# A change to a kernel

A Trainium2 kernel in raw Bass. Each change is traced through the code before it is run; then its result is given, and at the end why.

## The inputs

From the reference program:

~~~python
D_MODEL = 2048
BATCH = 1
SEQ = 256
DEPTH = 1
DEC_BATCH = 8
DEC_SEQ = 4
PAST_LEN = 1024
PAGE_SIZE = 128
HEAD_DIM = 128
A_GROUPS = ((128, 1), (512, 4), (2048, 16))
A_HPG = 2
A_HEADS = A_HPG * len(A_GROUPS)
A_QBLK = 128
B_HEADS = 4
B_BLOCK = 256
B_TOPK = 3
B_QBLK = 128
C_CHUNK = 128
C_GROUPS = 4
C_GROUP_DIM = 128
C_WIDTH = C_GROUPS * C_GROUP_DIM
D_WINDOWS = (2, 4, 8, 16)
D_GROUP_DIM = 128
D_WIDTH = len(D_WINDOWS) * D_GROUP_DIM
D_STATE = max(D_WINDOWS) - 1
D_FF = 5632
CONV_W = 3
REL_BUCKETS = 32
REL_MAX_EXACT = 16
REL_MAX_DIST = 2048
N_BIAS_HEADS = A_HEADS + B_HEADS
N_BRANCH = 4
EPS = 1e-6
NEG = -1e30
A_W = A_HEADS * HEAD_DIM
A_OUT = A_HPG * HEAD_DIM
B_W = B_HEADS * HEAD_DIM
OFF_AQ = 0
OFF_AK = OFF_AQ + A_W
OFF_AV = OFF_AK + A_W
OFF_BQ = OFF_AV + A_W
OFF_BK = OFF_BQ + B_W
OFF_BV = OFF_BK + B_W
OFF_C = OFF_BV + B_W
OFF_D = OFF_C + 2 * C_WIDTH
OFF_G = OFF_D + D_WIDTH
N_IN = OFF_G + N_BRANCH * D_MODEL
~~~

The reference program's inputs, by name, type and shape:

~~~text
x_prompt: float32 [1, 256, 2048]
x_sample: float32 [8, 4, 2048]
cache_win0: float32 [1, 8, 128, 2, 2, 128]
cache_win1: float32 [1, 8, 512, 2, 2, 128]
cache_win2: float32 [1, 8, 1024, 2, 2, 128]
cache_k: float32 [1, 80, 128, 4, 128]
cache_v: float32 [1, 80, 128, 4, 128]
page_table: int32 [8, 8]
state_pool: float32 [1, 8, 15, 512]
state_conv: float32 [1, 8, 2, 11264]
rel_bias_table: float32 [32, 10]
norm_mix_pre: float32 [1, 2048]
w_in: float32 [1, 2048, 13568]
c_ln_g: float32 [1, 512]
c_ws: float32 [1, 4, 128, 128]
c_bs: float32 [1, 4, 128]
d_w: float32 [1, 4, 128, 128]
d_scale: float32 [1, 512]
p_a: float32 [1, 256, 2048]
p_b: float32 [1, 512, 2048]
p_c: float32 [1, 512, 2048]
p_d: float32 [1, 512, 2048]
w_o: float32 [1, 2048, 2048]
norm_mix_post: float32 [1, 2048]
norm_ffn_pre: float32 [1, 2048]
w_up: float32 [1, 2048, 11264]
conv_w: float32 [1, 3, 11264]
conv_b: float32 [1, 11264]
w_down: float32 [1, 5632, 2048]
norm_ffn_post: float32 [1, 2048]
~~~

## The kernel

This version passes the check below. Parts that the changes do not touch are left out, as marked.

~~~python
from contextlib import ExitStack
import numpy as np
import concourse.bass as bass
from concourse import mybir
F32 = mybir.dt.float32
F32R = mybir.dt.float32r
I32 = mybir.dt.int32
ALU = mybir.AluOpType
ACT = mybir.ActivationFunctionType
AX = mybir.AxisListType
P = 128
D_MODEL, KC = 2048, 16
NP_TOK, NB, NT = 256, 8, 4
NS = NB * NT
TOK = NP_TOK + NS
A_HEADS, B_HEADS, HPG = 6, 4, 2
N_HEADS = A_HEADS + B_HEADS
PAST, NPG = 1024, 8
# ... lines 19 to 37 left out
N_GATE, N_PROJ, SLOTS = 64, 16, 7
# ... lines 39 to 48 left out
        self.sem, self.known, self.key = sem, known, key
# ... lines 50 to 60 left out
    def at(self, name, i=None, back=0):
        n, loop = self.known.get((self.key, name), (1, None))
        if loop is None:
            return n
        per = self.known.get((self.key, "per", loop), 0)
        n -= back * per
        assert n >= 0, (self.key, name)
        return n if i is None else i * per + n
# ... lines 69 to 105 left out
def build(nc, known, d, o, ctx):
# ... lines 107 to 111 left out
    R_Z = R_XN + 2 * KC * CH
# ... lines 113 to 115 left out
    R_VTOK = R_M + N_O * CH
# ... lines 117 to 119 left out
    def sb(name, shape, dt, at):
        return nc.alloc_sbuf_tensor_at(name, shape, dt, offset=at)
    small = [R_SMALL]
    def keep(name, shape, dt=F32):
        n = 4
        for s in shape[1:]:
            n *= s
        at = small[0]
        small[0] += (n + 31) // 32 * 32
        return sb(name, shape, dt, at)
# ... lines 130 to 161 left out
    k_half = sb("k_half", [P, 4, 512], F32, R_Z)
    w1 = sb("w1", [P, 4, 512], F32, R_Z + 8192)
    w0 = sb("w0", [P, 512], F32, R_Z + 16384)
    kt_2 = sb("kt_2", [P, HPG, 2, P], F32, R_Z + 18432)
    v_half = sb("v_half", [P, 4, 512], F32, R_Z + 20736)
# ... lines 167 to 174 left out
    w2 = sb("w2", [P, 2, 512], F32, R_VTOK + 15872)
# ... lines 176 to 202 left out
    z_own = keep("z_own", [P, 30, NS])
# ... lines 204 to 206 left out
    pages = keep("pages", [1, NB * NPG], I32)
# ... lines 208 to 235 left out
    def view(t, n_part, off, dims):
        a = t[:]
        return bass.AP(a.tensor, a.offset + off, [[a.ap[0][0], n_part]] + dims)
# ... lines 239 to 241 left out
    pool = Count(sem("pool_done"), known, "pool")
    landed = {k: sem(f"landed_{k}") for k in
              ["prow", "nrow", "tab", "tab2", "oh_prompt", "x", "u", "x_saved", "hist", "ws", "dw", "small", "pages",
# ... lines 245 to 248 left out
    k_landed, v_landed = sem("k_landed"), sem("v_landed")
    win_landed = [sem(f"win{g}_landed") for g in range(3)]
# ... lines 251 to 256 left out
    keys_turned, scored = sem("keys_turned"), sem("scored")
# ... lines 258 to 279 left out
    NU = len(units)
    NA = NU - 2 * B_HEADS
    def room(k):
        if k < NA:
            return 3 * (k % 2), 768 * (k % 2), k % 3, 6 * 512
        return (k - NA) % 6, 256 * (k % 3), k % 3, (6 + k % 2) * 512
    def ahead(k):
        return min(k + (2 if k >= NA - 1 else 1), NU - 1)
# ... lines 288 to 296 left out
    def _(sp):
        sp.dma_start(x_nat[0:NS, 2, :], d["x_sample"].rearrange("n t c -> (n t) c")).then_inc(landed["x"], 16)
# ... lines 299 to 302 left out
        for name, dst, src in (
# ... lines 304 to 306 left out
                ("nrow", nrow[48:64, :], d["norm_ffn_post"][0].rearrange("(c p) -> c p", p=P)),
                ("nrow", nrow[64:68, :], d["c_ln_g"][0].rearrange("(c p) -> c p", p=P)),
                ("nrow", nrow[68:72, :], d["d_scale"][0].rearrange("(c p) -> c p", p=P)),
                ("tab", tab[0:32, :], d["rel_bias_table"])):
            sp.dma_start(dst, src).then_inc(landed[name], 16)
        def load(no, src):
            u, _, slot, _ = no
            if not isinstance(u, int) or u >= N_RAW:
                need = u - (N_RAW - 1)
                if not isinstance(need, int):
                    need = sp.snap(sp.to_reg(need))
                    sp.wait_ge(landed["x"], 16)
                sp.wait_ge(lo_ready, need)
            sp.dma_start(w_raw[slot][:, 0:src.shape[1], 0:src.shape[2]], src).then_inc(w_landed[slot], 16)
        def rows(w, r0, k, c0, n=UNIT_COLS):
            return w[bass.ds(r0, k * P), bass.ds(c0, n)].rearrange("(k p) c -> p k c", p=P)
        w_in, w_up, w_down = d["w_in"][0], d["w_up"][0], d["w_down"][0]
        def mix_group(i, h, g):
            for j in range(4):
                load(unit_no(4, 8, i, 4 * h + j), rows(w_in, j * 512, SEG, g * UNIT_COLS))
        for j in range(4):
            load(unit_no(0, 8, 0, j), rows(w_in, j * 512, SEG, 0))
        for name, dst, src in (
                ("tab2", tab2[0:32, :], d["rel_bias_table"]),
                ("tab2", tab2[32:64, :], d["rel_bias_table"]),
                ("prow", prow[:, 0:3, :], d["conv_w"][0].rearrange("w (c p) -> c w p", p=P)),
                ("prow", prow[:, 3, :], d["conv_b"][0].rearrange("(c p) -> c p", p=P)),
                ("oh_prompt", oh_prompt[:, :, :], d["c_prompt"].rearrange("b (g i) -> b g i", g=4)),
                ("pages", pages[:, :], d["page_table"].rearrange("n q -> (n q)").rearrange("(a m) -> a m", a=1)),
                ("small", bs[:, :, :], d["c_bs"]),
                ("small", ramp[:, :], d["c_ramp"].to_broadcast([P, 64])),
                ("small", spread[:, :], d["c_spread"]),
                ("small", same[:, :], d["c_same"]),
                ("small", rank[:, :], d["c_rank"])):
            sp.dma_start(dst, src).then_inc(landed[name], 16)
        with sp.Fori(0, 4) as i:
            for h in range(2):
                mix_group(i, h, i * 2 + (1 + h))
        for s in range(4):
            sp.wait_ge(u_stored[s], 16 * len(range(s, N_HEADS, 4)))
        sp.dma_start(U[:, :, :], bass.AP(u_dram.ap().tensor, P - 1, [[383, P], [P * 384, N_HEADS], [1, 256]]))\
            .then_inc(landed["u"], 16)
        for j in range(4):
            load(unit_no(36, 8, 0, j), rows(w_in, j * 512, SEG, 9 * UNIT_COLS))
        for j in range(4):
            load(unit_no(40, 8, 0, j), rows(w_in, j * 512, SEG, 10 * UNIT_COLS, 256))
        def store(dst, src):
            n_stored[0] += 16
            sp.dma_start(dst, src).then_inc(stored, 16)
        for m in range(2):
            sp.wait_ge(act.sem, act.at(("k_tok", m)))
            sp.wait_ge(dve.sem, dve.at(("v_tok", m)))
            for g in range(3):
                if g == 0 and m == 0:
                    continue
                t0 = 0 if g == 0 else m * P
                dst = o[2 + g][0, 0, t0:t0 + P]
                store(dst[:, 0].rearrange("p h e -> p (h e)"), k_tok[:, m, 256 * g:256 * g + 256])
                store(dst[:, 1].rearrange("p h e -> p (h e)"), v_tok[:, m, 256 * g:256 * g + 256])
            store(o[5][0, 0, m * P:m * P + P].rearrange("p h e -> p (h e)"), k_tok[:, m, 768:1280])
            store(o[6][0, 0, m * P:m * P + P].rearrange("p h e -> p (h e)"), v_tok[:, m, 768:1280])
        sp.wait_ge(act.sem, act.at(("k_tok", 2)))
        sp.wait_ge(dve.sem, dve.at(("v_tok", 2)))
        for g in range(3):
            L = WIN_LEN[g] + (NT if g == 2 else 0)
            dst = o[9 + g][0]
            for kv_i, src in ((0, k_tok[0:NS, 2, 256 * g:256 * g + 256]), (1, v_own[:, 256 * g:256 * g + 256])):
                for n in range(NB):
                    store(dst[n, L - NT:L, kv_i].rearrange("t h e -> t (h e)"), src[NT * n:NT * n + NT, :])
        store(o[12][0].rearrange("n t h e -> (n t) (h e)"), k_tok[0:NS, 2, 768:1280])
        store(o[13][0].rearrange("n t h e -> (n t) (h e)"), v_own[:, 768:1280])
        sp.wait_ge(dve.sem, dve.at(("vc", 2)))
        store(o[14][0].rearrange("n t c -> (n t) c"), vc_tok[0:NS, 2, :])
        sp.wait_ge(act.sem, act.at("xd_own"))
        store(o[7][0, 0], xd_rows[0:HIST, 0, :])
        for n in range(NB):
            store(o[15][0, n, HIST - NT:HIST], xd_rows[NT * n:NT * n + NT, 1, :])
        store(o[15][0, :, 0:HIST - NT], d["state_pool"][0, :, NT:HIST])
        n_stored[1] = n_stored[0]
        sp.wait_ge(stored, n_stored[0])
# ... lines 387 to 420 stand in the diff
                load(unit_no(U_MIX, 16, 0, v), rows(w_in, j * 512, SEG, i * UNIT_COLS + (OFF_G + b * D_MODEL)))
            elif v < N_GATE + N_PROJ:
                i, b = (v - N_GATE) // 4, v % 4
                load(unit_no(U_MIX, 16, 0, v), rows(d["p_" + "abcd"[b]][0], 0, P_CHUNKS[b], i * UNIT_COLS))
        def sig_load(p):
            if p >= 4:
# ... lines 427 to 459 stand in the diff
        sp.wait_ge(unit_done, U_PROJ)
        sp.wait_ge(sig_saved, 16 * N_PROJ)
        for p in range(4):
            sig_load(p)
        for p in range(N_PROJ):
            gate_load(N_GATE + p + 4)
            if p + 4 < N_PROJ:
                sig_load(p + 4)
        with sp.Fori(0, 2) as i:
            for g in range(2):
                for j in range(4):
                    load(unit_no(U_GATE, 8, i, 4 * g + j), rows(d["w_o"][0], j * 512, SEG, i * 1024 + g * UNIT_COLS))
        def up(i):
            for v in range(2):
                for j in range(4):
                    load(ffn_unit(i, 4 * v + j), rows(w_up, j * 512, SEG, i * UNIT_COLS + v * D_FF))
        def down(i):
            for j in range(4):
                load(ffn_unit(i, 8 + j if not (isinstance(i, int) and i == 11) else j),
                     rows(w_down, i * 512 - 512, SEG, j * UNIT_COLS))
        up(0)
        up(1)
        down(1)
        with sp.Fori(2, 11) as i:
            up(i)
            down(i)
        down(11)
        sp.wait_ge(act.sem, act.at("tail_rows"))
        for c in range(7):
            nk = 13 if c < 2 * FC - 84 else 12
            r = c * TAIL
            for t, rows_out in ((0, o[8][0, 0]), (2, o[16][0].rearrange("n t c -> (n t) c"))):
                k = rows_out.shape[0]
                dst = bass.AP(rows_out.tensor, rows_out.offset + c * P, [[2 * D_FF, k], [7 * P, nk], [1, P]])
                store(dst, tail_rows[r + t:r + t + k, 0:nk, :])
        for m in range(3):
            sp.wait_ge(act.sem, act.at(("y", m)))
            sp.wait_ge(dve.sem, dve.at(("y", m)))
            if m < 2:
                store(o[0][0, m * P:m * P + P], y_nat[:, m, :])
            else:
                store(o[1].rearrange("n t c -> (n t) c"), y_nat[0:NS, 2, :])
        sp.wait_ge(stored, n_stored[0])
        sp.wait_ge(copied, 16 * NB * len(WINDOW_PIECES))
    @block.gpsimd
    def _(e):
        e.memset(ident[:, :], 0.0).then_inc(pool.sem, pool.step("ident0"))
        e.memset(ones[:, :], 1.0).then_inc(pool.sem, pool.step("ones"))
        e.wait_ge(pool.sem, pool.at("ident0"))
        e.affine_select(out=ident[:, :], in_=ident[:, :], compare_op=ALU.not_equal, fill=1.0, base=0,
                        pattern=[[-1, P]], channel_multiplier=1).then_inc(pool.sem, pool.step("ident"))
        e.wait_ge(pool.sem, pool.at("ident"))
        e.memset(tab[32:33, :], NEG).then_inc(pool.sem, pool.step("tab_neg"))
        e.wait_ge(pool.sem, pool.at("tab_neg"))
        e.memset(tab2[64:65, :], NEG).then_inc(pool.sem, pool.step("tab2_neg"))
        e.wait_ge(pool.sem, pool.at("tab2_neg"))
        e.memset(tab_a[:, :, :], 0.0).then_inc(pool.sem, pool.step("tab_a0"))
        e.memset(tab_b[:, :, :], 0.0).then_inc(pool.sem, pool.step("tab_b0"))
        e.wait_ge(lo_ready, U_MIX)
        e.wait_ge(z_copied, 11)
        e.memset(xe_a[:, :, 0:HIST], 0.0).then_inc(pool.sem, pool.step("xe0"))
        e.tensor_copy(xe_a[:, :, HIST:XS], Z[:, X_D:N_MIX, 0:NP_TOK]).then_inc(pool.sem, pool.step("xe1"))
        for c in range(4):
            e.tensor_copy(view(xe_a, P, c * XE + XS + HIST, [[HIST + NT, NB], [1, NT]]),
                          view(Z, P, (X_D + c) * TOK + NP_TOK, [[NT, NB], [1, NT]]))\
                .then_inc(pool.sem, pool.step(("xe2", c)))
        e.wait_ge(pool.sem, pool.at(("xe2", 3)))
        e.wait_ge(dve.sem, dve.at("xe_hist"))
        e.tensor_tensor(xe_b[:, :, 1:XE], xe_a[:, :, 1:XE], xe_a[:, :, 0:XE - 1], ALU.add)\
            .then_inc(pool.sem, pool.step("s2"))
        e.wait_ge(pool.sem, pool.at("s2"))
        e.tensor_tensor(xe_a[:, 1:4, 3:XE], xe_b[:, 1:4, 3:XE], xe_b[:, 1:4, 1:XE - 2], ALU.add)\
            .then_inc(pool.sem, pool.step("s4"))
        e.wait_ge(pool.sem, pool.at("s4"))
        e.tensor_tensor(xe_b[:, 2:4, 7:XE], xe_a[:, 2:4, 7:XE], xe_a[:, 2:4, 3:XE - 4], ALU.add)\
            .then_inc(pool.sem, pool.step("s8"))
        e.wait_ge(pool.sem, pool.at("s8"))
        e.tensor_tensor(xe_a[:, 3, 15:XE], xe_b[:, 3, 15:XE], xe_b[:, 3, 7:XE - 8], ALU.add)\
            .then_inc(pool.sem, pool.step("s16"))
        e.wait_ge(act.sem, act.at("ws_T"))
        e.affine_select(out=ws_T[:, :, :], in_=ws_T[:, :, :], compare_op=ALU.is_ge, fill=0.0, base=0,
                        pattern=[[0, 4], [1, P]], channel_multiplier=-1).then_inc(pool.sem, pool.step("ws_T"))
        e.tensor_copy(z_own[:, Q_A:V_A, :], Z[:, Q_A:V_A, NP_TOK:TOK]).then_inc(pool.sem, pool.step("z_own0"))
        e.tensor_copy(view(z_own, P, V_A * NS, [[3 * NS, HPG], [NS, 3], [1, NS]]),
                      view(Z, P, V_A * TOK + NP_TOK, [[TOK, HPG], [2 * TOK, 3], [1, NS]]))\
            .then_inc(pool.sem, pool.step("z_own1"))
        e.tensor_copy(z_own[:, Q_B:V_B, :], Z[:, Q_B:V_B, NP_TOK:TOK]).then_inc(pool.sem, pool.step("z_own"))
# ... lines 547 to 571 stand in the diff
            e.tensor_tensor(x1[:, 4 * q:4 * q + 4, :], x1[:, 4 * q:4 * q + 4, :], m_T[:, 4 * q:4 * q + 4, :],
                            ALU.add).then_inc(pool.sem, pool.step(("x1", q)))
        e.wait_ge(dve.sem, dve.at("hist_c"))
        e.wait_ge(dve.sem, dve.at(("ffn_pre", "lo", 3)))
        for s in range(2):
            e.memset(H[s][:, :, 0:2], 0.0).then_inc(pool.sem, pool.step(("H0", s)))
        with e.Fori(0, 11) as i:
            e.wait_ge(conv_step, i * 24)
            for s in range(2):
                for k in range(2):
                    e.tensor_copy(view(H[s], P, HS + k, [[HW, 4], [NT + 2, NB]]),
                                  view(hist_c, P, i * 64 + (FC * s * 16 + k), [[16, 4], [2, NB]]))\
                        .then_inc(hist_put, 1)
            for s in range(2):
                e.wait_ge(h_copied, i * 4 + (2 * s + 2))
                e.tensor_copy(view(tails, P, i * (4 * TAIL) + FC * s * TAIL, [[TAIL, 4], [1, 2]]),
                              H[s][:, :, NP_TOK:HS]).then_inc(tails_put, 1)
                for k in range(2):
                    e.tensor_copy(view(tails, P, i * (4 * TAIL) + (FC * s * TAIL + 2 + k), [[TAIL, 4], [2, NB]]),
                                  view(H[s], P, HS + NT + k, [[HW, 4], [NT + 2, NB]])).then_inc(tails_put, 1)
        for q in (0, 2):
            e.wait_ge(dve.sem, dve.at(("ffn_post", "w", 4 * q + 3)))
            e.tensor_tensor(m_T[:, 4 * q:4 * q + 4, :], m_T[:, 4 * q:4 * q + 4, :], x1[:, 4 * q:4 * q + 4, :],
                            ALU.add).then_inc(pool.sem, pool.step(("yf", q)))
    @block.scalar
    def _(e):
        def hi(no, k=SEG, n=UNIT_COLS):
            u, r, slot, s = no
            e.wait_ge(w_landed[slot], r * 16 + 16)
            if not isinstance(u, int) or u >= N_SPLIT:
                e.wait_ge(unit_done, u - 1)
            e.activation(w_hi[s][:, 0:k, 0:n], w_raw[slot][:, 0:k, 0:n], ACT.Copy).then_inc(hi_ready, 1)
        def squares(tag, src, sq, q, ready):
            for s, v in ready:
                e.wait_ge(s, v)
            e.activation(sq[:, q], src[:, 4 * q:4 * q + 4, :], ACT.Square).then_inc(act.sem, act.step((tag, "sq", q)))
        def root(tag):
            e.wait_ge(dve.sem, dve.at((tag, "var")))
            e.activation(stat[:, 1, :], stat[:, 0, :], ACT.Sqrt).then_inc(act.sem, act.step((tag, "sd")))
        def norm_hi(tag, src, q):
            e.wait_ge(dve.sem, dve.at((tag, "w", 4 * q + 3)))
            e.activation(xn_hi[:, 4 * q:4 * q + 4, :], src[:, 4 * q:4 * q + 4, :], ACT.Copy)\
                .then_inc(act.sem, act.step((tag, "hi", q)))
        for c in range(1, KC, 2):
            e.wait_ge(pe.sem, pe.at(("xT", c)))
            e.activation(x_T[:, c, :], ps[:, 5, 0:TOK], ACT.Copy).then_inc(act.sem, act.step(("x_T", c)))
        e.wait_ge(dve.sem, dve.at(("x_T", KC - 2)))
        e.wait_ge(act.sem, act.at(("x_T", KC - 1)))
        e.dma_start(x_dram.ap(), x_T[:, :, :]).then_inc(landed["x_saved"], 16)
        for q in range(4):
            squares("mix_pre", x_T, sq_a, q, [])
        hi(unit_no(0, 8, 0, 0))
        root("mix_pre")
        hi(unit_no(0, 8, 0, 1))
        def bias_rows(h0, h1):
            for h in range(h0, h1):
                e.wait_ge(pe.sem, pe.at(("urow", h)))
                if h >= 4:
                    e.wait_ge(u_stored[h % 4], 16 * (h // 4))
                e.activation(urow[:, h % 4, :], ps[:, 4 + h % 3, 0:384], ACT.Copy)\
                    .then_inc(act.sem, act.step(("urow", h)))
            for h in range(h0, h1):
                e.wait_ge(act.sem, act.at(("urow", h)))
                e.dma_start(u_dram.ap()[h], urow[:, h % 4, :]).then_inc(u_stored[h % 4], 16)
        bias_rows(0, 2)
        norm_hi("mix_pre", xw, 0)
        bias_rows(2, 3)
        for q in range(1, 4):
            norm_hi("mix_pre", xw, q)
        bias_rows(3, 6)
        def z_out(g, side, n, done):
            e.wait_ge(unit_done, done)
            e.activation(Z[:, bass.ds(g * 4, n), :], ps[:, 4 * side:4 * side + n, 0:TOK], ACT.Copy).then_inc(z_copied, 1)
        hi(unit_no(0, 8, 0, 2))
        bias_rows(6, 9)
        hi(unit_no(0, 8, 0, 3))
        bias_rows(9, N_HEADS)
        with e.Fori(0, 4) as i:
            for h in range(2):
                for j in range(4):
# ... lines 652 to 661 left out
        e.dma_start(ws_nat[:, :, :], d["c_ws"][0].rearrange("g t s -> t g s")).then_inc(landed["ws"], 16)
        e.wait_ge(lo_ready, U_MIX)
        e.dma_start(dw[:, :, :], d["d_w"][0].rearrange("g c e -> c g e")).then_inc(landed["dw"], 16)
        e.dma_start(hist_rows[:, :], d["state_pool"][0].rearrange("n j c -> (n j) c")).then_inc(landed["hist"], 16)
# ... lines 666 to 682 left out
        e.wait_ge(landed["x_saved"], 16)
# ... lines 684 to 688 left out
        def prompt_out(k):
            groups, oc, m = units[k]
            e.wait_ge(pe.sem, pe.at(("PV", k)))
            e.activation(O[:, oc, m * P:m * P + P], ps[:, room(k)[0], 384:512], ACT.Copy)\
# ... lines 693 to 700 left out
        for k, (groups, oc, m) in enumerate(units):
# ... lines 702 to 705 left out
            if k >= NA - 1 and k + 1 < NU:
# ... lines 707 to 710 left out
            if k < NA - 1:
# ... lines 712 to 715 left out
        def gate_hi(v):
            if v < N_GATE + N_PROJ:
                hi(unit_no(U_MIX, 16, 0, v), k=SEG if v < N_GATE else P_CHUNKS[v % 4])
            elif v < N_GATE + N_PROJ + 2:
# ... lines 720 to 725 left out
        def even_keys(n, q):
            e.wait_ge(keys_turned, 8 * n + q + 1)
# ... lines 728 to 742 left out
        def out_a(n):
            e.wait_ge(pe.sem, pe.at(("pv_a", n)))
# ... lines 745 to 747 left out
        def out_b(n):
            e.wait_ge(pe.sem, pe.at(("pv_b", n)))
# ... lines 750 to 766 left out
        for v in range(N_GATE):
            n, t = v // SLOTS, v % SLOTS
# ... lines 769 to 807 left out
        e.dma_start(x1[:, :, :], x_dram.ap()).then_inc(landed["x_back"], 16)
        for c in range(8):
            rows_in = d["state_conv"][0].rearrange("n t c -> (n t) c")
            e.dma_start(crow[16 * c:16 * c + 16, :, :],
                        bass.AP(rows_in.tensor, rows_in.offset + c * P, [[2 * D_FF, 16], [8 * P, 11], [1, P]]))\
                .then_inc(landed["crow"], 16)
# ... lines 814 to 842 left out
        def window_copy(i, piece):
            if not isinstance(i, int):
# ... lines 845 to 848 left out
                def flat(a, at):
                    a = a.rearrange("l n r v h e -> (l n) (r v h e)")
                    return a[bass.ds(i - 3, 1), at:at + size].rearrange("a (p x) -> p (a x)", p=rows)
# ... lines 852 to 909 left out
    def _(e):
# ... lines 911 to 946 left out
        e.wait_ge(landed["tab"], 16)
# ... lines 948 to 959 left out
        e.wait_ge(landed["tab2"], 32)
# ... lines 961 to 983 left out
        e.wait_ge(landed["x_saved"], 16)
# ... lines 985 to 1016 left out
        for m in range(3):
            e.wait_ge(pe.sem, pe.at(("mix", m)))
            t0, n = m * P, P if m < 2 else NS
            e.tensor_tensor(O[:, 6:10, t0:t0 + n], view(ps, P, (3 + m) * 512, [[n, 4], [1, n]]),
                            Z[:, U_C:V_C, t0:t0 + n], ALU.mult).then_inc(dve.sem, dve.step(("oc", m)))
# ... lines 1022 to 1036 left out
        def logits(k):
            groups, oc, m = units[k]
# ... lines 1039 to 1041 left out
            e.wait_ge(pe.sem, pe.at(("S", k)))
            if k >= 2:
                e.wait_ge(pe.sem, pe.at(("PT", k - 2 if k < NA else max(NA - 2, k - 3))))
# ... lines 1045 to 1051 left out
        def normalise(k):
            groups, oc, m = units[k]
# ... lines 1054 to 1060 left out
        e.wait_ge(landed["u"], 16)
# ... lines 1062 to 1066 left out
        def gate_lo(v):
            if v < N_GATE + N_PROJ:
                lo(unit_no(U_MIX, 16, 0, v), k=SEG if v < N_GATE else P_CHUNKS[v % 4])
            elif v < N_GATE + N_PROJ + 2:
# ... lines 1071 to 1084 left out
        def odd_keys(n, q):
            e.wait_ge(keys_turned, 8 * n + q + 1)
# ... lines 1087 to 1109 left out
        def logits_b(n, half):
            e.wait_ge(scored, 2 * n + half + 1)
            if n and half == 0:
                e.wait_ge(pe.sem, pe.at(("ptb", n - 1)))
            e.tensor_reduce(col[:, 6 + 2 * half:8 + 2 * half], view(ps, P, 2 * 512, [[BLOCK_KEYS, 2], [1, BLOCK_KEYS]]),
                            AX.X, ALU.add).then_inc(dve.sem, dve.step(("blocks", n)))
            e.scalar_tensor_tensor(out=L_b[:, 512 * half:512 * half + 512], in0=ps[:, 2, :], scalar=SCALE,
                                   in1=bias_b[:, 512 * half:512 * half + 512], op0=ALU.mult, op1=ALU.add)\
                .then_inc(dve.sem, dve.step(("L_b0" if half == 0 else "L_b1", n)))
# ... lines 1119 to 1145 left out
        for v in range(N_GATE):
            n, t = v // SLOTS, v % SLOTS
# ... lines 1148 to 1211 left out
        e.wait_ge(landed["x_back"], 16)
# ... lines 1213 to 1324 left out
    def _(e):
# ... lines 1326 to 1346 left out
        e.wait_ge(landed["x"], 16)
# ... lines 1348 to 1363 left out
        e.wait_ge(landed["nrow"], 16 * 6)
# ... lines 1365 to 1367 left out
        e.wait_ge(landed["prow"], 32)
# ... lines 1369 to 1372 left out
        e.wait_ge(landed["oh_prompt"], 16)
# ... lines 1374 to 1411 left out
        e.wait_ge(landed["ws"], 16)
# ... lines 1413 to 1421 left out
        e.wait_ge(landed["hist"], 16)
# ... lines 1423 to 1433 left out
        e.wait_ge(landed["small"], 16 * 5)
# ... lines 1435 to 1450 left out
        e.wait_ge(landed["dw"], 16)
# ... lines 1452 to 1455 left out
        def logits(k):
            groups, oc, m = units[k]
            if k >= 2:
                e.wait_ge(act.sem, act.at(("O", k - 2 if k < NA else max(NA - 2, k - 4))))
# ... lines 1460 to 1462 left out
            mm.then_inc(pe.sem, pe.step(("S", k)))
        e.wait_ge(act.sem, act.at(("od", 3)))
        e.wait_ge(dve.sem, dve.at(("oc", 2)))
        logits(0)
        for k, (groups, oc, m) in enumerate(units):
# ... lines 1468 to 1472 left out
            if k:
                e.wait_ge(act.sem, act.at(("pt", k - 1 if k < NA else max(NA - 1, k - 2))))
# ... lines 1475 to 1505 left out
        for h in range(HPG):
            mm = turn(ps[0:96, 3, h * P:h * P + P], view(z_own, P, (V_A + 3 * h) * NS, [[1, 96]]), P)
# ... lines 1508 to 1510 left out
        def turn_keys(n, q):
            half, h = q // 4, q % 4
            if h == 0:
                e.wait_ge(k_landed, 64 * (2 * n + half) + 64)
            if q >= 2:
                e.wait_ge(keys_odd if q % 2 else keys_even, 4 * n + q // 2)
            elif n:
                k = dve if q % 2 else act
                e.wait_ge(k.sem, k.at(("kt_a", q + 2, n - 1)))
            for r in range(4):
                mm = turn(ps[:, q % 2, r * P:r * P + P], k_half[:, r, h * P:h * P + P], P)
            mm.then_inc(keys_turned, 1)
        def scores(n, half):
            e.wait_ge(keys_even, 4 * n + 2 * half + 2)
            e.wait_ge(keys_odd, 4 * n + 2 * half + 2)
            if half:
# ... lines 1527 to 1565 left out
        def values_b(n, half):
            e.wait_ge(act.sem, act.at(("pt_b", n)) if half == 0 else act.at(("oa", n)))
            if half == 0:
                e.wait_ge(act.sem, act.at(("E_a", n)))
            e.wait_ge(v_landed, 64 * (2 * n + half) + 64)
            for pg in range(4 * half, 4 + 5 * half):
                for h in range(B_HEADS):
                    v = v_half[:, pg % 4, h * P:h * P + P] if pg < 8 else v_own[:, 768 + h * P:768 + h * P + P]
                    mm = e.matmul(ps[32 * h:32 * h + 32, 3, 0:P], pt_b[0:P if pg < 8 else NS, pg, h, :], v,
                                  start=pg == 0, stop=pg == 8, skip_group_check=True)
            mm.then_inc(pe.sem, pe.step(("pv_b" if half else "pv_b0", n)))
        def values_a(n):
            e.wait_ge(dve.sem, dve.at(("pt_a", n)))
            for t in range(NT):
                e.matmul(ps[32 * t:32 * t + 32, 3, 128:384], pt_a[:, 0, t, :], w0[:, 256:512],
                         start=False, stop=False, skip_group_check=True)
            for t in range(NT):
                e.matmul(ps[32 * t:32 * t + 32, 3, 128:384], pt_a[:, 1, t, :], w1[:, t, 256:512],
                         start=False, stop=False, skip_group_check=True)
            for t in range(NT):
                a, b = t // 2, t % 2
                e.matmul(ps[32 * t:32 * t + 32, 3, 128:384], pt_a[64 * a:64 * a + 64, 2, t, :],
                         w2[64 * a:64 * a + 64, b, 256:512], start=False, stop=False, skip_group_check=True)
# ... lines 1589 to 1591 left out
            mm.then_inc(pe.sem, pe.step(("pv_a", n)))
# ... lines 1593 to 1599 left out
        def near_keys(n):
            e.wait_ge(win_landed[1], 64 * n + 64)
            for h in range(HPG):
                e.wait_ge(keys_odd if h else keys_even, 4 * n + 4)
                for r in range(4):
                    mm = turn(ps[:, h, r * P:r * P + P], w1[:, r, h * P:h * P + P], P)
                mm.then_inc(pe.sem, pe.step(("kTa", h, n)))
        def own_b(n):
# ... lines 1608 to 1611 left out
            for h in range(B_HEADS):
                mm = e.matmul(ps[32 * h:32 * h + 32, 3, 448:448 + NS], qs_b[:, h, :], z_own[:, K_B + h, :],
                              start=True, stop=True, skip_group_check=True)
            mm.then_inc(pe.sem, pe.step(("own_b", n)))
        def far_keys(n):
            e.wait_ge(win_landed[2], 64 * n + 64)
            e.wait_ge(act.sem, act.at(("kt_a", 0, n)))
            for h in range(HPG):
                for b in range(2):
                    mm = turn(ps[:, 0, (2 * h + b) * P:(2 * h + b) * P + P], w2[:, b, h * P:h * P + P], P)
            mm.then_inc(pe.sem, pe.step(("kTa", 2, n)))
            e.wait_ge(win_landed[0], 16 * n + 16)
            e.wait_ge(dve.sem, dve.at(("kt_a", 1, n)))
            for h in range(HPG):
                mm = turn(ps[:, 1, h * P:h * P + P], w0[:, h * P:h * P + P], P)
            mm.then_inc(pe.sem, pe.step(("kTa", 3, n)))
        def own_a(n):
            e.wait_ge(q_put, 3 * n + 3)
            e.wait_ge(dve.sem, dve.at(("L_b", n)))
            for g in range(3):
                for h in range(HPG):
                    for t in range(NT):
                        e.matmul(ps[32 * t:32 * t + 32, 3, 320 + 32 * g:352 + 32 * g], qs_a[:, g, h, t, :],
                                 z_own[:, K_A + 2 * g + h, :], start=h == 0, stop=h == 1, skip_group_check=True)
        e.wait_ge(act.sem, act.at(("bias_b", 1)))
        e.wait_ge(dve.sem, dve.at("bias_own_b"))
        for v in range(N_GATE):
            n, t = v // SLOTS, v % SLOTS
# ... lines 1640 to 1702 left out
        e.wait_ge(landed["crow"], 16 * 8)
# ... lines 1704 to 1757 left out
_INS = ["x_prompt", "x_sample", "cache_win0", "cache_win1", "cache_win2", "cache_k", "cache_v", "page_table",
# ... lines 1759 to 1765 left out
def kernel(**inputs):
# ... lines 1767 to 1771 left out
    for _ in range(2):
        nc = bacc.Bacc("TRN2", target_bir_lowering=False, num_devices=1, dynamic_dma_scratch_size=2048)
        d = {n: nc.dram_tensor(f"in_{n}", a.shape, mybir.dt.from_np(a.dtype), kind="ExternalInput").ap()
# ... lines 1775 to 1780 left out
~~~

## The check

Each version is built for the chip and then run in the instruction-level simulator with its race detector on. The run must end, and the outputs must be finite and agree with the reference within bounds. A version can fail by a data race, a semaphore race, a deadlock, NaN or inf, wrong values, a read of memory that it has not written, or a refusal by the build. The simulator fills memory that was never written with NaN and refuses most reads of bytes that still belong to an earlier tile.

## Change 1, to the kernel above

~~~diff
--- before.py
+++ after.py
@@ -387,34 +387,6 @@
         sp.wait_ge(pe.sem, pe.at(("dy", 3)))
         for row, dst, n in ((0, 0, 32), (0, 32, 32), (32, 64, 1)):
             sp.dma_start(oh_sample[dst:dst + n, :], d["c_sample"][row:row + n, :]).then_inc(landed["oh_sample"], 16)
-        def page_loads(n, cache, half, dst, landed_at):
-            for q in range(4):
-                page = sp.value_load(pages[0:1, n * NPG + 4 * half + q:n * NPG + 4 * half + q + 1], min_val=0,
-                                     max_val=cache.shape[0] - 1)
-                sp.dma_start(dst[:, q:q + 1, :], cache[bass.ds(page, 1)].rearrange("a p h e -> p a (h e)"))\
-                    .then_inc(landed_at, 16)
-        def key_loads(n, half):
-            if n or half:
-                sp.wait_ge(keys_turned, 8 * n + 4 * half)
-            page_loads(n, d["cache_k"][0], half, k_half, k_landed)
-        def value_loads(n, half):
-            if half:
-                sp.wait_ge(pe.sem, pe.at(("pv_b0", n)))
-            elif n:
-                sp.wait_ge(pe.sem, pe.at(("pv_b", n - 1)))
-            page_loads(n, d["cache_v"][0], half, v_half, v_landed)
-        def near_loads(n):
-            if n:
-                sp.wait_ge(pe.sem, pe.at(("pv_a", n - 1)))
-            rows1 = d["cache_win1"][0, n].rearrange("(p r) v h e -> p r (v h e)", r=4)
-            for r in range(4):
-                sp.dma_start(w1[:, r, :], rows1[:, r, :]).then_inc(win_landed[1], 16)
-            sp.dma_start(w0[:, :], d["cache_win0"][0, n].rearrange("p v h e -> p (v h e)")).then_inc(win_landed[0], 16)
-        def far_loads(n):
-            rows2 = d["cache_win2"][0, n].rearrange("(p r) v h e -> p r (v h e)", r=16)
-            for r in range(4):
-                a, b = r // 2, r % 2
-                sp.dma_start(w2[64 * a:64 * a + 64, b, :], rows2[:, r, :]).then_inc(win_landed[2], 16)
         def gate_load(v):
             if v < N_GATE:
                 i, b, j = v // 16, v // 4 % 4, v % 4
@@ -427,33 +399,14 @@
                 sp.wait_ge(p_used, p - 3)
             sp.dma_start(sig_back[p % 4][:, :, :], sig_dram.ap()[p]).then_inc(sig_landed[p % 4], 16)
         sp.wait_ge(pe.sem, pe.at(("S", NA - 1)))
-        sp.wait_ge(dve.sem, dve.at(("oc", 2)))
-        sp.wait_ge(pool.sem, pool.at("z_own"))
-        sp.wait_ge(landed["pages"], 16)
         gate_load(0)
-        key_loads(0, 0)
-        near_loads(0)
         sp.wait_ge(pe.sem, pe.at(("PV", NU - 1)))
         sp.wait_ge(dve.sem, dve.at(("P", NU - 1)))
         sp.wait_ge(pe.sem, pe.at("bias"))
         for v in range(1, 4):
             gate_load(v)
-        far_loads(0)
-        value_loads(0, 0)
         for v in range(N_GATE):
             gate_load(v + 4)
-            n, t = v // SLOTS, v % SLOTS
-            if n < NB and t == 1:
-                key_loads(n, 1)
-            if 0 < n <= NB and t == 2:
-                value_loads(n - 1, 1)
-            if 0 < n < NB and t == 3:
-                near_loads(n)
-                far_loads(n)
-            if n + 1 < NB and t == 4:
-                key_loads(n + 1, 0)
-            if 0 < n < NB and t == 4:
-                value_loads(n, 0)
             if v % 4 == 3:
                 sp.wait_ge(sig_ready, v // 4 + 1)
                 sp.dma_start(sig_dram.ap()[v // 4], sig[:, :, :]).then_inc(sig_saved, 16)
@@ -547,25 +500,79 @@
         e.wait_ge(landed["oh_sample"], 48)
         e.tensor_copy(oh_r[:, 0:R_CAUSAL], oh_sample[:, 0:R_CAUSAL]).then_inc(pool.sem, pool.step("oh_r0"))
         e.tensor_copy(oh_r[:, R_CAUSAL:OH_R], oh_sample[:, S_CAUSAL:S_SELF]).then_inc(pool.sem, pool.step("oh_r"))
+        def page_loads(n, cache, half, dst, landed_at):
+            for q in range(4):
+                page = e.value_load(pages[0:1, n * NPG + 4 * half + q:n * NPG + 4 * half + q + 1], min_val=0,
+                                     max_val=cache.shape[0] - 1)
+                e.dma_start(dst[:, q:q + 1, :], cache[bass.ds(page, 1)].rearrange("a p h e -> p a (h e)"))\
+                    .then_inc(landed_at, 16)
+        def key_loads(n, half):
+            if n or half:
+                e.wait_ge(keys_turned, 8 * n + 4 * half)
+            page_loads(n, d["cache_k"][0], half, k_half, k_landed)
+        def value_loads(n, half):
+            if half:
+                e.wait_ge(pe.sem, pe.at(("pv_b0", n)))
+            elif n:
+                e.wait_ge(pe.sem, pe.at(("pv_b", n - 1)))
+            page_loads(n, d["cache_v"][0], half, v_half, v_landed)
+        def near_loads(n):
+            if n:
+                e.wait_ge(pe.sem, pe.at(("pv_a", n - 1)))
+            rows1 = d["cache_win1"][0, n].rearrange("(p r) v h e -> p r (v h e)", r=4)
+            for r in range(4):
+                e.dma_start(w1[:, r, :], rows1[:, r, :]).then_inc(win_landed[1], 16)
+            e.dma_start(w0[:, :], d["cache_win0"][0, n].rearrange("p v h e -> p (v h e)")).then_inc(win_landed[0], 16)
+        def far_loads(n):
+            rows2 = d["cache_win2"][0, n].rearrange("(p r) v h e -> p r (v h e)", r=16)
+            for r in range(4):
+                a, b = r // 2, r % 2
+                e.dma_start(w2[64 * a:64 * a + 64, b, :], rows2[:, r, :]).then_inc(win_landed[2], 16)
+        def first_loads():
+            key_loads(0, 0)
+            near_loads(0)
         e.memset(qs_b[:, :, :], 0.0).then_inc(pool.sem, pool.step("qb0"))
         e.wait_ge(stored, n_stored[1])
         e.memset(pt_a[:, :, :, :], 0.0).then_inc(pool.sem, pool.step("pt_a0"))
+        e.wait_ge(pe.sem, pe.at(("S", NA - 1)))
+        e.wait_ge(dve.sem, dve.at(("oc", 2)))
+        e.wait_ge(landed["pages"], 16)
+        e.wait_ge(pool.sem, pool.at("z_own"))
+        first_loads()
         e.wait_ge(pe.sem, pe.at(("PV", NU - 1)))
         e.memset(pt_b[:, :, :, :], 0.0).then_inc(pool.sem, pool.step("pt_b0"))
         e.memset(qs_a[:, :, :, :, :], 0.0).then_inc(pool.sem, pool.step("qa0"))
         e.wait_ge(pool.sem, pool.at("qa0"))
-        def sample_queries(n):
+        def queries_b(n):
             if n:
                 e.wait_ge(pe.sem, pe.at(("own_b", n - 1)))
             e.tensor_copy(qs_b[:, :, 0:NT], view(z_own, P, n * NT + Q_B * NS, [[NS, B_HEADS], [1, NT]]))\
                 .then_inc(q_put, 1)
+        def queries_a(n):
             if n:
                 e.wait_ge(pe.sem, pe.at(("s_a", n - 1)))
             for h in range(HPG):
                 e.tensor_copy(view(qs_a, P, 128 * h + h, [[256, 3], [32, NT]]),
                               view(z_own, P, n * NT + (Q_A + h) * NS, [[2 * NS, 3], [1, NT]])).then_inc(q_put, 1)
+        queries_b(0)
+        queries_a(0)
+        far_loads(0)
+        value_loads(0, 0)
         for n in range(NB):
-            sample_queries(n)
+            if n:
+                queries_a(n)
+            key_loads(n, 1)
+            if n:
+                value_loads(n - 1, 1)
+                near_loads(n)
+                far_loads(n)
+            if n + 1 < NB:
+                key_loads(n + 1, 0)
+            if n:
+                value_loads(n, 0)
+            if n + 1 < NB:
+                queries_b(n + 1)
+        value_loads(NB - 1, 1)
         e.wait_ge(landed["x_back"], 16)
         for q in (0, 2):
             e.wait_ge(dve.sem, dve.at(("mix_post", "w", 4 * q + 3)))
~~~

### Trace

1. Hunks in order.
 - Hunk 1 removes `page_loads`, `key_loads`, `value_loads`, `near_loads` and `far_loads` from the SP block. They touch `k_half`, `v_half`, `w0`, `w1`, `w2`, `pages`, `k_landed`, `v_landed` and `win_landed`.
 - Hunk 2 removes three SP waits (`oc` 2, `z_own`, `landed["pages"]`) and every call of those helpers. SP keeps the gate loads and the `sig` stores.
 - Hunk 3 puts the helpers in the gpsimd block and adds waits for `S` NA-1, `oc` 2, `pages` and `z_own`. It also splits `sample_queries` into `queries_b` and `queries_a` and writes one loop over n.

2. Operands. The moved DMAs run HBM to SBUF with no transpose, and every printed tile is F32. If the caches are fp32 there is no cast either, and the Trainium skill's DMA page lets GpSimd issue casts anyway. GpSimd touches no PSUM here. `e.value_load` reads `pages`, which SP loads with `.then_inc(landed[name], 16)`, and Pool now has `e.wait_ge(landed["pages"], 16)` before `first_loads()`. The names `n_stored`, `k_half` and `pages` belong to the outer function or to `build`, so they resolve.

3. Does the Pool queue have descriptor room? The build sets `dynamic_dma_scratch_size=2048`. The DMA page of the Trainium skill gives 9 read and 9 write descriptors per engine for a 128-partition transfer. It puts each ring on 16 partitions. If 2048 is bytes per partition, a whole ring region holds 16 × 2048 / 16 = 2048 descriptors, or 128 per engine. One w1 row slice is 2048 bytes per partition, far less than that limit in descriptor count. Pool could issue 4 key loads, 4 near loads and 1 w0 load, then 4 far and 4 value loads: 17 × 9 = 153 per engine if none drained. They drain without waiting on semaphores, and the later eight wait for `PV`. Whether the builder splits the scratch differently is not shown, so this remains a residual risk, not a finding.

4. Are the first key and near loads ordered after the old readers of Z? By its printed offsets, `k_half` is bytes 0 to 8192 from R_Z, `w1` runs to 16384 and `w0` to 18432. One Z chunk is 288 × 4 = 1152 bytes, so these cover chunks 0 to 15. Pool waits for `S` NA-1 and `oc` 2. The `z_own` copies are Pool's own, and `e.wait_ge(pool.sem, pool.at("z_own"))` stands before `first_loads()`. The three waits removed from SP therefore reappear on the queue that needs them.

5. Does SP's `gate_load(0)` lose an order? It writes a `w_raw` slot, guarded by `sp.wait_ge(lo_ready, need)`. PE waits for `dve.at(("oc", 2))` before `logits(0)`, so the retained `S` NA-1 wait still implies `oc` 2. `z_own` is not implied, but those copies read Z and write `z_own`. The placement of `w_raw` is left out.

6. Are `far_loads(0)` and `value_loads(0, 0)` ordered? SP used to wait for `PV` NU-1, `P` NU-1 and `bias`. Pool waits only for `PV` NU-1. `P` leads to the transpose, then to `pt`, then to `PV`, so that part follows from the chain, with the middle lines partly left out. `v_half` starts at 20736 = 18 × 1152 and ends at 28928, inside Z, whose B chunks are read until the last `S`; the last `PV` covers them. `oh_r` is written earlier than that, while those B chunks are still live, so it would not sit under `v_half`. `w2` is R_VTOK + 15872, 4096 bytes. Its old contents may be token rows, and `e.wait_ge(stored, n_stored[1])` covers stores. Whether a bias operand lies there is in omitted lines. The bias wait on SP also precedes `gate_load(1)`, which remains behind it, so it may belong to that load alone.

7. Query counts. Old increments for n=0 were 1 (b), then 2 and 3 (a). The new code gives `queries_b(0)` = 1 and `queries_a(0)` = 3. At the end of trip 0, `queries_b(1)` gives 4, and trip 1 starts with `queries_a(1)`, giving 6. For n=7, b gives 22 and a gives 24. `own_a` waits `3 * n + 3`, which is 24 at n=7. Each meaning is kept.

8. Loads on trip 0: `key_loads(0,1)` waits `keys_turned` 4, then `key_loads(1,0)` waits 8, then `queries_b(1)` waits `own_b(0)`. Trip 3: `queries_a(3)` waits `s_a` 2, keys half 1 waits 28, values (2,1) wait `pv_b0` 2, near waits `pv_a` 2, far follows, keys (4,0) wait 32, values (3,0) wait `pv_b` 2, and b waits `own_b` 3. Trip 7 skips keys 8 and `queries_b(8)`, then `value_loads(7, 1)` follows. `k_landed` reaches 64 per half, 1024 in all, matching `64 * (2 * n + half) + 64`. The old t order 1, 2, 3, 4 gave the same sequence, including value (7,1).

9. Can Pool and PE form a circle? The new coupling is that `queries_a(n)` waits for `s_a` n-1 ahead of `key_loads(n,1)`. This would hang if PE issued `turn_keys(n,4)` before `s_a` n-1. The PE schedule is left out. `values_b(n-1,0)` waits for `E_a` n-1, and its `pv_b0` frees the second value half, formerly issued at t=2 of n. The far keys also precede `turn_keys(n,0)` through `kt_a`. That points to `s_a` n-1 lying early, before the second key half. The other new coupling is `queries_b(n+1)` behind `pv_b` n-1 and `keys_turned` 8n+8. Both belong to trip n, before `scores` of n+1, so no cycle appears in what is printed.

10. Is any load's landing weaker than before? Each load uses the same semaphore, and each reuse waits for PE, which itself waited for all 64 or 16. Far loads carry no wait, but `near_loads(n)` ahead on the same queue waited `pv_a` n-1, whose matmuls read `w2`. Pool issue follows that wait. The DMA page's rule about sharing a semaphore among DMAs is met because PE waits for the full total of each group.

11. Weighing. No printed line breaks. The riskiest new access is `far_loads(0)` into `w2` without the `bias` wait, closed as far as printed by `e.wait_ge(pe.sem, pe.at(("PV", NU - 1)))` and the `stored` wait. Behind it come the unseen PE order around `s_a` and the small descriptor scratch. The forecast is a pass.

Verdict before the run: it passes the check (chance of passing: 73 in 100).

### Result

The version passed the check. It also gave the right result on a Trainium2 chip.

## Why change 1 passed

A near version failed with a data race:

~~~text
RaceCondition: Single-core race (core 0)
WRITE(k_half_86) without proper synchronization with prior op READ(Z_51) which is Pool instruction #24, but this WRITE is only synchronized with Pool instructions through #23. The current op is SDMA packets on SWDGE queue 0 (qPoolDynamic) engines 0,1,2,3,4,5,6,7,8,9,10,11,12,13,14,15 (#0 on engine 0).
Prior Instruction I-972 :  PL TensorCopy out=[dt.float32@z_own_132_set:[[960, 128], [1, 384]]] in=[dt.float32@Z_51_set+256:[[12096, 128], [288, 12], [1, 32]]]  update:S[pool_done]++1
[cut]
~~~

From that version to this one:

~~~diff
--- before.py
+++ after.py
@@ -538,4 +538,5 @@
         e.wait_ge(dve.sem, dve.at(("oc", 2)))
         e.wait_ge(landed["pages"], 16)
+        e.wait_ge(pool.sem, pool.at("z_own"))
         first_loads()
         e.wait_ge(pe.sem, pe.at(("PV", NU - 1)))
~~~

The access at stake is the first write of `k_half`. `key_loads(0, 0)` writes it, bytes 0 to 8192 from `R_Z`, and the near version's message shows that those bytes overlap `Z`. Pool itself reads `Z` in the `z_own` copies shortly before.

The deciding line is `e.wait_ge(pool.sem, pool.at("z_own"))` ahead of `first_loads()`. The near version lacked only that line. Its message names a WRITE to `k_half_86` from SWDGE queue 0 against Pool instruction #24, a TensorCopy of 12 chunks of 32 columns. That is `Z[:, Q_A:V_A, NP_TOK:TOK]`. The write was synchronized with Pool only through #23.

The rule comes from the skill's GPSIMD page and the message. Program order on Pool does not show that a copy has finished on every core, so a DMA issued after it that overwrites the copy's bytes needs a wait for its completion or an explicit drain. In the passing kernel SP issued the loads behind `sp.wait_ge(pool.sem, pool.at("z_own"))`. This version carries that wait to the new issuer.

Pool gained the `S` NA-1 and `oc` 2 waits too. SP dropped its `oc` 2 wait, but its remaining `S` wait still implies `oc` 2 through the PE block. The near version on a chip: not run.

The trace in hindsight. The forecast was right. Step 4 decided it: it matched `k_half`, `w1` and `w0` to `Z` and closed the overlap with the `z_own` wait, though it did not say why Pool needs a wait on its own copies. Steps 7 and 8 recount correctly: 24 at n=7, and 28 and 32 on trip 3.

Step 2's "every printed tile is F32" is too wide: `pages` is I32, and only the destinations of the moved loads are all F32. The conclusion about the moved DMAs is unaffected.

Step 3's "17 × 9 = 153" applies a 128-partition descriptor count to the four far loads, which write 64 partitions each; the page gives no count for those.

Steps 6 and 9 rested on left-out lines, and "That points to" in step 9 is a guess. The run settles for this build the doubts over the scratch, the dropped `bias` wait and the `s_a` order. Step 11 ranked `w2` riskiest, whereas the run of the near version points to `k_half`.

To carry over. When DMA issue moves onto Pool, check that each earlier Pool instruction touching the destination bytes is covered by a wait or an explicit drain before the DMA, even though both stand on one queue.
